# A change to a kernel

A Trainium2 kernel in raw Bass. Each change is traced through the code before it is run; then its result is given, and at the end why.

## The inputs

From the reference program:

~~~python
D_MODEL = 2048
BATCH = 1
SEQ = 256
DEPTH = 1
GRID_W = 64
NA_HEADS = 8
NA_HEAD_DIM = 128
NA_WIDTH = NA_HEADS * NA_HEAD_DIM
NA_MAX_ROWS = 8
NA_COLS = 16
S5_GROUP = 16
S5_GROUPS = 64
S5_WIDTH = S5_GROUP * S5_GROUPS
S5_STATE = 64
D_FF = 256 * (-(-8 * D_MODEL // (3 * 256)))
IN_COLS = 3 * NA_WIDTH + S5_WIDTH + 2 * D_MODEL
LN_EPS = 1e-5
DEEPNORM_ALPHA = (2.0 * DEPTH) ** 0.25
DEEPNORM_BETA = (8.0 * DEPTH) ** -0.25
kernel_name = "hybrid_natten_s5_gated_deepnorm"
_drawn_inputs = setup_inputs
def setup_inputs(seed: int = 0) -> dict:
    key = jax.random.key(seed)
    ks = jax.random.split(key, 32)
    f32 = jnp.float32
    L = DEPTH
    nrm = lambda k, shape, sc: jax.random.normal(k, shape, f32) * sc
    n = jnp.arange(S5_STATE, dtype=f32)
    return {
        "x": nrm(ks[0], (BATCH, SEQ, D_MODEL), 1.0),
        "w_in": nrm(ks[1], (L, D_MODEL, IN_COLS), D_MODEL ** -0.5),
        "b_gate": nrm(ks[2], (L, 2 * D_MODEL), 0.02),
        "na_rpb": nrm(ks[3], (L, NA_HEADS, 2 * NA_MAX_ROWS - 1, 2 * NA_COLS - 1), 0.1),
        "w_na_out": nrm(ks[4], (L, NA_WIDTH, D_MODEL), NA_WIDTH ** -0.5),
        "s5_a_re": -0.5 + nrm(ks[5], (L, 2, S5_GROUPS, S5_STATE), 0.01),
        "s5_a_im": math.pi * n + nrm(ks[6], (L, 2, S5_GROUPS, S5_STATE), 0.01),
        "s5_log_dt": jax.random.uniform(ks[7], (L, 2, S5_GROUPS), f32, math.log(1e-3), math.log(1e-1)),
        "s5_b_re": nrm(ks[8], (L, 2, S5_GROUPS, S5_STATE, S5_GROUP), (2 * S5_GROUP) ** -0.5),
        "s5_b_im": nrm(ks[9], (L, 2, S5_GROUPS, S5_STATE, S5_GROUP), (2 * S5_GROUP) ** -0.5),
        "s5_c_re": nrm(ks[10], (L, 2, S5_GROUPS, S5_GROUP, S5_STATE), (2 * S5_STATE) ** -0.5),
        "s5_c_im": nrm(ks[11], (L, 2, S5_GROUPS, S5_GROUP, S5_STATE), (2 * S5_STATE) ** -0.5),
        "s5_d": nrm(ks[12], (L, S5_GROUPS, S5_GROUP), 1.0),
        "w_glu": nrm(ks[13], (L, S5_WIDTH, S5_WIDTH), S5_WIDTH ** -0.5),
        "b_glu": nrm(ks[14], (L, S5_WIDTH), 0.02),
        "w_s5_out": nrm(ks[15], (L, S5_WIDTH, D_MODEL), S5_WIDTH ** -0.5),
        "w_out": nrm(ks[16], (L, D_MODEL, D_MODEL), DEEPNORM_BETA * D_MODEL ** -0.5),
        "ln1_g": 1.0 + nrm(ks[17], (L, D_MODEL), 0.02),
        "ln1_b": nrm(ks[18], (L, D_MODEL), 0.02),
        "w_ffn_gate": nrm(ks[19], (L, D_MODEL, D_FF), D_MODEL ** -0.5),
        "w_ffn_up": nrm(ks[20], (L, D_MODEL, D_FF), D_MODEL ** -0.5),
        "w_ffn_down": nrm(ks[21], (L, D_FF, D_MODEL), DEEPNORM_BETA * D_FF ** -0.5),
        "ln2_g": 1.0 + nrm(ks[22], (L, D_MODEL), 0.02),
        "ln2_b": nrm(ks[23], (L, D_MODEL), 0.02),
    }
def setup_inputs(seed=0):
    import zlib
    import numpy as np
    out = dict(_drawn_inputs(seed))
    spreads = {}
    factors = {'b_gate': 52.792,
     'na_rpb': 8.0,
     's5_a_re': 64.0,
     's5_a_im': 60.592,
     's5_log_dt': 62.0,
     's5_b_re': 64.0,
     's5_b_im': 64.0,
     's5_c_re': 64.0,
     's5_c_im': 64.0,
     'b_glu': 56.612,
     'ln1_g': 2.712,
     'ln1_b': 2.726,
     'ln2_g': 8.015,
     'ln2_b': 8.153}
    for name, (base, spread) in spreads.items():
        noise = np.random.default_rng([zlib.crc32(name.encode()), seed]).standard_normal(out[name].shape)
        drawn = base * np.exp(spread * noise) if base else spread * noise
        out[name] = __import__('jax').numpy.asarray(drawn.astype(out[name].dtype))
    for name, factor in factors.items():
        out[name] = (out[name] * factor).astype(out[name].dtype)
    return out
~~~

## The kernel

This version passes the check below. Parts that the changes do not touch are left out, as marked.

~~~python
from contextlib import ExitStack
import numpy as np
import concourse.bass as bass
from concourse import mybir
F32 = mybir.dt.float32
F32R = mybir.dt.float32r
I32 = mybir.dt.int32
ALU = mybir.AluOpType
ACT = mybir.ActivationFunctionType
AX = mybir.AxisListType
P = 128
T = 256
TT = T // P
D = 2048
KD = D // P
HEADS = 8
# ... lines 17 to 22 stand in the diff
KS = SW // P
GROUPS = 64
GC = 16
NS = 64
DFF = 5632
KF = DFF // P
EPS = 1e-5
# ... lines 30 to 35 stand in the diff
SPL = 3
PER_F = 12
TILES = 8
AT = 8
# ... lines 40 to 46 stand in the diff
H_NA1 = H_LOOP + PER_F * HEADS
# ... lines 48 to 51 left out
H_FF = H_WO + 4 * (KD // 2)
H_DN = H_FF + 4 * KF
H_END = H_DN + 4 * (KF // 2)
N_U, N_V, N_LOOP = 0, 8, 12
# ... lines 56 to 60 left out
U_ORDER = [(0, 0), (1, 0), (2, 0), (0, 1), (1, 1), (2, 1)] + [(n, h) for n in range(3, KS) for h in range(2)]
# ... lines 62 to 67 stand in the diff
MAGIC = 12582912.0
# ... lines 69 to 76 stand in the diff
        def at(name, shape, dt, kb):
            return nc.alloc_sbuf_tensor_at(name, shape, dt, offset=B0 + int(kb * 1024))
        def sem(name):
            return ctx.enter_context(nc.semaphore(name))
        raw = at("raw", [P, RAW, HC], F32, 0)
        whi = at("whi", [P, SPL, HC], F32R, 16)
# ... lines 83 to 90 stand in the diff
        act8a = at("act8a", [P, KS, 2, T], F32R, 74)
        u = at("u", [P, KS, T], F32, 90)
# ... lines 93 to 119 stand in the diff
        lnrow = at("lnrow", [P, 2, D], F32, 178)
        ev = at("ev", [P, 4, T], F32, 194)
        ev2 = at("ev2", [P, 4, T], F32, 198)
        hT = at("hT", [P, 2, 2, T], F32, 202)
# ... lines 124 to 129 stand in the diff
        uv_copied, loop_copied, res_added = sem("uv_copied"), sem("loop_copied"), sem("res_added")
        x_landed = [sem(f"x_landed{i}") for i in range(XP)]
        x_hi, x_lo = sem("x_hi"), sem("x_lo")
        col_landed, par_landed = sem("col_landed"), sem("par_landed")
# ... lines 134 to 148 stand in the diff
        ga_sig, gs_sig, na_gated = sem("ga_sig"), sem("gs_sig"), sem("na_gated")
        glu_sig, glu_y, glu_hi, glu_lo = (sem(n) for n in ("glu_sig", "glu_y", "glu_hi", "glu_lo"))
        so_gated, mix_ready, mix_hi, mix_lo = sem("so_gated"), sem("mix_ready"), sem("mix_hi"), sem("mix_lo")
        xtok_landed, ln1_landed, ln2_landed = sem("xtok_landed"), sem("ln1_landed"), sem("ln2_landed")
# ... lines 153 to 188 left out
        def _(sp):
            def load(m, c):
                if not (isinstance(m, int) and 12 * m + c < RAW):
                    sp.wait_ge(lo_ready, 12 * m + (c - RAW + 1))
# ... lines 193 to 224 stand in the diff
                passes(k, False)
            passes(HEADS // 2 - 1, True)
            for c in range(H_NA1, H_S5O + KD):
# ... lines 228 to 248 left out
            for i in LN2_STORES:
                if i in LN2_DVE:
                    sp.wait_ge(ln2_dve, LN2_DVE.index(i) + 1)
                else:
                    sp.wait_ge(ln2_pool, LN2_POOL.index(i) + 1)
                t, b = i // 4, slice(i % 4 * 512, i % 4 * 512 + 512)
                sp.dma_start(out[t * P:(t + 1) * P, b], hp[:, t, b]).then_inc(stored, 16)
            sp.wait_ge(stored, 16 * len(LN2_STORES))
# ... lines 257 to 278 stand in the diff
                ins.then_inc(tab_step, 1)
# ... lines 280 to 285 left out
            def cmul(ore, oim, are, aim, bre, bim, n):
                t1, t2 = (b[:, 0:GROUPS * min(n, 4)].rearrange("p (g n) -> p g n", n=min(n, 4)) for b in big)
# ... lines 288 to 341 left out
            def products(f, p, i):
                s = TILES * f + i
                pool.wait_ge(z_ready, 2 * s + 2)
                if i >= 4 or not (isinstance(f, int) and f == 0):
                    pool.wait_ge(y_done, 2 * f + i // 4)
                zc, e, o = z[:, i % 2, :, :], E[:, i % 4, :, :], prod[:, i % 4, :, :]
                for j in range(2):
# ... lines 349 to 388 stand in the diff
                one_pass(k, 0)
                one_pass(k, 1)
# ... lines 391 to 404 left out
        def _(act):
# ... lines 406 to 414 left out
            for i in range(XP):
                act.wait_ge(x_landed[i], 16)
# ... lines 417 to 436 stand in the diff
                for f in range(2):
                    act.dma_start(vcur[:, f, :, :], v_dram[:, DH * f:DH * f + DH].rearrange("(t p) n -> p t n", p=P)
                                  ).then_inc(v_staged[f], 16)
            def table_rev(k, p, i):
                s = TILES * (2 * k + p) + i
# ... lines 442 to 447 stand in the diff
                for t in range(TT):
                    act.activation(S[:, t, :], S[:, t, :], ACT.Exp, bias=sm[:, 1, t:t + 1],
                                   accum_out=sm[:, 2, t:t + 1]).then_inc(exp_ready, 1)
# ... lines 451 to 459 left out
            def loop_copy(k, p, o):
                f = 2 * k + p
                act.wait_ge(w_used, PER_F * f + (H_LOOP + 2 * o + 2))
                src = ps[bank_of(N_LOOP + o)][:, 0:T].rearrange("p (o n) -> p o n", o=1)
                if o < 2:
                    if not (isinstance(f, int) and f < 2):
                        act.wait_ge(sc_ready, f - 1)
                    dst = qk[:, p, o:o + 1, :]
                else:
                    g = ga if o < 4 else gs
                    dst = g[:, bass.ds(2 * f + o % 2, 1), :]
                act.activation(dst, src, ACT.Copy).then_inc(loop_copied, 1)
            def one_pass(k, p, first):
                c0 = H_LOOP + PER_F * p
                for j in range(PER_F):
                    split_hi(2 * k, c0 + j)
                    if j == 1 and not first:
# ... lines 477 to 484 stand in the diff
                        stage_v01()
                    if j == 11:
                        pt_copy(2 * k + p)
                    if j == 1 and not first:
# ... lines 489 to 497 stand in the diff
                one_pass(k, 0, False)
                one_pass(k, 1, False)
            act.wait_ge(col_landed, 16)
            loop_copy(HEADS // 2 - 1, 1, 5)
            for j in range(8):
                split_hi(0, H_NA1 + j)
                if j == 0:
                    attn_hi(HEADS - 1)
                if j == 5:
                    act.wait_ge(fin_step, 2 * KS)
                    uf = u[:, :, :]
# ... lines 509 to 560 left out
            def gate(m, i, c):
                act.wait_ge(w_used, 12 * m + (H_FF + c + 1))
                if not isinstance(m, int) or m > 0:
                    act.wait_ge(mid_ready, 3 * m + i - 2)
# ... lines 565 to 571 stand in the diff
                if g >= 2:
                    act.wait_ge(hT_lo, g - 1)
                for e in range(2):
                    t = 2 * g + e
                    act.activation(hT[:, g % 2, e, :], ps[4 + g % 4][:, e * T:(e + 1) * T], ACT.Identity,
                                   scale=col[:, 40 + t:41 + t], bias=col[:, 56 + t:57 + t]).then_inc(hT_f32, 1)
# ... lines 578 to 614 left out
        def _(dve):
# ... lines 616 to 619 left out
            def low(o, full, hi, s):
                dve.tensor_tensor(o, full, hi.bitcast(F32), ALU.subtract).then_inc(s, 1)
# ... lines 622 to 691 left out
            def first_entries():
# ... lines 693 to 699 left out
                step(dve.memset(base_all[:, :, O_B + BT], 0.0))
                put(O_B + 1, CY)
# ... lines 702 to 707 stand in the diff
                low(act16[:, 2 * i:2 * i + 2, 1, :], xraw[:, 2 * i:2 * i + 2, :], act16[:, 2 * i:2 * i + 2, 0, :], x_lo)
                if i in X_TO_W and X_TO_W[i] < 3:
# ... lines 710 to 717 stand in the diff
                    if j == 3:
                        dve.wait_ge(par_landed, 16)
# ... lines 720 to 725 stand in the diff
                        dve.tensor_copy(vout[:, t, :], ps[bank_of(N_V + t)][:, :]).then_inc(uv_copied, 1)
            def v_last():
                dve.wait_ge(w_used, H_V + 16)
# ... lines 729 to 731 left out
            def turn(k, p, i):
# ... lines 733 to 748 left out
                for j in range(2):
                    dve.tensor_tensor_scan(z[:, i % 2, j, :], r, wz[:, j, :], 0.0, ALU.mult, ALU.add).then_inc(z_ready, 1)
            def finish(f, p):
# ... lines 752 to 758 stand in the diff
                dve.tensor_tensor(uf, ft, ps[YB][:, T:2 * T][:, ::-1].rearrange("p (o n) -> p o n", o=1), ALU.add
# ... lines 760 to 766 stand in the diff
                dve.scalar_tensor_tensor(out=S[:, :, :], in0=ps[AB][:, :].rearrange("p (t n) -> p t n", t=TT), scalar=SCALE,
                                         in1=bm[:, p, :, :], op0=ALU.mult, op1=ALU.add).then_inc(soft_step, 1)
                dve.wait_ge(soft_step, 3 * f + 1)
# ... lines 770 to 786 stand in the diff
                    split_lo(2 * k, c0 + j)
                    if j == 1 and first:
                        v_last()
                    if j == 4 and not first:
                        finish(2 * k + p - 1, 1 - p)
                    if j == 2 and not first:
# ... lines 793 to 800 stand in the diff
            one_pass(0, 0, True)
            one_pass(0, 1, False)
# ... lines 803 to 958 left out
        def _(pe):
# ... lines 960 to 1002 left out
            def s5_in(k, p, i):
                f = 2 * k + p
# ... lines 1005 to 1029 stand in the diff
                f = 2 * k + p
# ... lines 1031 to 1033 left out
                for t in range(TT):
                    mm = pe.matmul(ps[AB][:, t * T:(t + 1) * T], qk[:, p, 0, t * P:(t + 1) * P], qk[:, p, 1, :],
                                   start=True, stop=True)
# ... lines 1037 to 1045 stand in the diff
                    for t in range(TT):
                        mm = pe.transpose(ps[TB][:, (b * TT + t) * P:(b * TT + t + 1) * P], S[:, t, b * P:(b + 1) * P],
# ... lines 1048 to 1057 left out
            def one_pass(k, p, first):
                for j in range(PER_F):
                    o = j // 2
                    n = N_LOOP + o
                    if j % 2 == 0:
                        if first and o < 3:
                            wait_bank(n)
                        else:
                            pe.wait_ge(loop_copied, 6 * (2 * k + p) + (o - 2))
                    c = H_LOOP + PER_F * p + j
                    wait_split(2 * k, c)
                    prod_a(2 * k, c, act16, 8 * (j % 2), 8, ps[bank_of(n)], j % 2 == 0, j % 2 == 1)
# ... lines 1070 to 1080 stand in the diff
                    if j == 9:
                        transposes(k, p)
                    if j == 11:
                        attend(2 * k + p, k, p)
# ... lines 1085 to 1092 left out
            for j in range(24):
# ... lines 1094 to 1097 left out
                wait_split(0, h)
# ... lines 1099 to 1105 stand in the diff
                if j == 0:
                    pe.wait_ge(glu_lo, KS)
# ... lines 1108 to 1162 left out
def kernel(**inputs):
# ... lines 1164 to 1181 left out
    wstream = np.concatenate([kind_a(u)[[2 * n + h for n, h in U_ORDER]], kind_b(v), loop, na[:8], kind_a(a["w_glu"][0]), na[8:],
                              kind_a(a["w_s5_out"][0]), kind_b(a["w_out"][0]), ff, kind_b(a["w_ffn_down"][0])])
    x = a["x"][0]
    xT = x.T.reshape(KD, P, T).transpose(1, 0, 2)
    def states(m):
# ... lines 1187 to 1218 stand in the diff
    args = {n: nc.dram_tensor(n, v.shape, F32, kind="ExternalInput").ap() for n, v in arrays.items()}
    out = nc.dram_tensor("out", (T, D), F32, kind="ExternalOutput").ap()
    build(nc, out=out, **args)
    r = run_bass_kernel_spmd(nc, [arrays], core_ids=[0])
    return r.results[0]["out"].reshape(1, T, D)
~~~

## The check

Each version is built for the chip and then run in the instruction-level simulator with its race detector on. The run must end, and the outputs must be finite and agree with the reference within bounds. A version can fail by a data race, a semaphore race, a deadlock, NaN or inf, wrong values, a read of memory that it has not written, or a refusal by the build. The simulator fills memory that was never written with NaN and refuses most reads of bytes that still belong to an earlier tile.

## Change 1, to the kernel above

~~~diff
--- before.py
+++ after.py
@@ -17,6 +17,7 @@
 DH = 128
 GRID_W = 64
 ROWS = T // GRID_W
+NA_ROWS = 8
 WIN = 16
 NW = HEADS * DH
 SW = 1024
@@ -30,6 +31,7 @@
 ALPHA = 2.0 ** 0.25
 SCALE = DH ** -0.5
 X_TO_W = {0: 0, 3: 1, 5: 2, 7: 3}
+LAG = 2
 XP = 8
 HC = 1024
 RAW = 4
@@ -40,7 +42,6 @@
 BT = 16
 BASE = 3 * AT + 2 * BT + 4
 O_A, O_B, O_R, O_KR, O_KI, O_NKI = 0, 3 * AT, BASE - 4, BASE - 3, BASE - 2, BASE - 1
-PACK = 512 + 2 * TILES * 32 + 1
 H_U = 0
 H_V = H_U + 2 * KS
 H_LOOP = H_V + 2 * KS
@@ -62,6 +63,7 @@
 FF_ORDER = [(0, 0), (1, 0), (2, 0), (3, 0), (0, 1), (1, 1), (2, 1), (3, 1), (4, 0), (4, 1), (5, 0), (5, 1)]
 LN2_DVE, LN2_POOL = [0, 1, 2, 4, 5], [3, 6, 7]
 LN2_STORES = [0, 3, 1, 2, 6, 4, 7, 5]
+U_EVAC = [i + LAG for i, (_, h) in enumerate(U_ORDER) if h == 1]
 EXP_C = [1 / 2, 1 / 6, 1 / 24, 1 / 120, 1 / 720, 1 / 5040]
 SIN_C = [-1 / 6, 1 / 120, -1 / 5040, 1 / 362880, -1 / 39916800, 1 / 6227020800]
 COS_C = [-1 / 2, 1 / 24, -1 / 720, 1 / 40320, -1 / 3628800, 1 / 479001600]
@@ -69,8 +71,7 @@
 LN2_HI, LN2_LO = 0.693359375, -2.12194440e-4
 TWO_PI = [6.28125, 0.0019340515136718750, 1.2556659146753e-06]
 BU_SLOT = [0, 1, 3, 4, 5, 7, 8, 9]
-LAG = 2
-def build(nc, wstream, xT, xtok, pack, params, bias, cols, lnrows, out):
+def build(nc, wstream, xT, xtok, b_rows, c_rows, params, bias, cols, lnrows, out):
     ctx = ExitStack()
     with ctx:
         B0 = (nc.sbuf_base + 63) // 32 * 32
@@ -83,8 +84,7 @@
         wlo = at("wlo", [P, SPL, HC], F32R, 28)
         act16 = at("act16", [P, KD, 2, T], F32R, 40)
         ident = at("ident", [P, P], F32, 72)
-        mask = at("mask", [P, GRID_W], F32, 72.5)
-        col = at("col", [P, 72], F32, 72.75)
+        col = at("col", [P, 80], F32, 72.75)
         stats = at("stats", [P, TT, 4, 6], F32, 73.125)
         lnm = at("lnm", [P, TT, 5], F32, 73.375)
         eps1 = at("eps1", [P, 1], F32, 73.5)
@@ -93,27 +93,35 @@
         ga = at("ga", [P, KD, T], F32, 98)
         gs = at("gs", [P, KD, T], F32, 114)
         xraw = at("xraw", [P, KD, T], F32, 98)
-        base_all = at("base_all", [P, GROUPS, BASE], F32, 114)
-        scratch = at("scratch", [P, 32, GROUPS], F32, 185)
-        vout = at("vout", [P, TT, 512], F32, 108)
+        cm_all = at("cm_all", [P, KS, 3, TILES, 32], F32, 98)
+        vout = at("vout", [P, TT, 512], F32, 122)
+        ctmp = at("ctmp", [P, 2, 2 * TILES, 32], F32, 126)
+        b_all = at("b_all", [P, KS, 512], F32, 74)
+        b_lo_all = at("b_lo_all", [P, KS, 512], F32R, 74)
+        b_hi_all = at("b_hi_all", [P, KS, 512], F32R, 133.75)
+        u_all = at("u_all", [P, KS, 2, T], F32R, 149.75)
+        c_all = at("c_all", [P, KS, 512], F32, 165.75)
+        scratch = at("scratch", [P, 32, GROUPS], F32, 181.75)
+        base_all = at("base_all", [P, GROUPS, BASE], F32, 190)
         base = at("base", [P, 2, TILES, BASE], F32, 130)
-        pk = at("pk", [P, 2, PACK], F32, 133.75)
-        cmat = at("cmat", [P, 2, TILES, 3, 32], F32, 142)
-        ctmp = at("ctmp", [P, 2, TILES, 32], F32, 148)
-        ucur = at("ucur", [P, 2, 2, T], F32, 150)
-        vcur = at("vcur", [P, 2, TT, DH], F32, 154)
-        qk = at("qk", [P, 2, 2, T], F32, 156)
-        bm = at("bm", [P, 2, TT, T], F32, 160)
-        S = at("S", [P, TT, T], F32, 164)
-        PT = at("PT", [P, TT, T], F32, 166)
-        sm = at("sm", [P, 4, TT], F32, 168)
-        fin_t = at("fin_t", [P, T], F32, 204.5)
-        E = at("E", [P, 4, 2, T], F32, 168.5)
-        tt12 = at("tt12", [P, 2, 2, P], F32, 176.5)
-        m12 = at("m12", [P, 2, 2, T], F32, 178.5)
-        wz = at("wz", [P, 2, T], F32, 182.5)
-        z = at("z", [P, 2, 2, T], F32, 184.5)
-        prod = at("prod", [P, 4, 4, T], F32, 188.5)
+        b3 = at("b3", [P, 2, 4, 256], F32R, 133.75)
+        u3 = at("u3", [P, 2, 4, T], F32R, 141.75)
+        b3_f32 = at("b3_f32", [P, 2, 4, 256], F32, 133.75)
+        u3_f32 = at("u3_f32", [P, 2, 4, T], F32, 141.75)
+        cmat = at("cmat", [P, 2, 3, TILES, 32], F32, 149.75)
+        vcur = at("vcur", [P, 2, TT, DH], F32, 155.75)
+        qk = at("qk", [P, 2, 2, T], F32, 157.75)
+        bm = at("bm", [P, 2, TT, T], F32, 161.75)
+        S = at("S", [P, TT, T], F32, 165.75)
+        PT = at("PT", [P, TT, T], F32, 167.75)
+        sm = at("sm", [P, 4, TT], F32, 169.75)
+        E = at("E", [P, 4, 2, T], F32, 170)
+        tt12 = at("tt12", [P, 2, 2, P], F32, 178)
+        m12 = at("m12", [P, 2, 2, T], F32, 180)
+        wz = at("wz", [P, 2, T], F32, 184)
+        z = at("z", [P, 2, 2, T], F32, 186)
+        prod = at("prod", [P, 4, 4, T], F32, 190)
+        fin_t = at("fin_t", [P, T], F32, 206)
         act8b = at("act8b", [P, KS, 2, T], F32R, 130)
         mid = at("mid", [P, KF, 2, T], F32R, 74)
         hp = at("hp", [P, TT, D], F32, 162)
@@ -124,6 +132,9 @@
         ps = [ctx.enter_context(nc.psum_tensor(f"bank{i}", [P, 512], F32)) for i in range(8)]
         BU0, YB, AB, TB = 3, 5, 6, 7
         base_dram = nc.dram_tensor("base_dram", [P, GROUPS, BASE], F32, kind="Internal").ap()
+        b_dram = nc.dram_tensor("b_dram", [P, KS, 2, 512], F32, kind="Internal").ap()
+        u_dram = nc.dram_tensor("u_dram", [P, KS, 2, T], F32, kind="Internal").ap()
+        cm_dram = nc.dram_tensor("cm_dram", [P, KS, 3 * TILES * 32], F32, kind="Internal").ap()
         v_dram = nc.dram_tensor("v_dram", [T, NW], F32, kind="Internal").ap()
         raw_landed = [sem(f"raw_landed{i}") for i in range(RAW)]
         hi_ready, lo_ready, w_used = sem("hi_ready"), sem("lo_ready"), sem("w_used")
@@ -134,15 +145,19 @@
         const_step = sem("const_step")
         par_step, par_done, tab_step, base_stored = sem("par_step"), sem("par_done"), sem("tab_step"), sem("base_stored")
         v_stored = [sem("v_stored0"), sem("v_stored1")]
-        pk_staged = [sem("pk_staged0"), sem("pk_staged1")]
+        b_landed, b_hi, b_lo, b_stored = sem("b_landed"), sem("b_hi"), sem("b_lo"), sem("b_stored")
+        u_hi, u_lo, u_stored = sem("u_hi"), sem("u_lo"), sem("u_stored")
+        c_landed, cm_step, cm_neg, cm_stored = sem("c_landed"), sem("cm_step"), sem("cm_neg"), sem("cm_stored")
+        cm_staged, u3_staged = [sem("cm_staged0"), sem("cm_staged1")], [sem("u3_staged0"), sem("u3_staged1")]
+        b3_staged = [sem("b3_staged_fwd"), sem("b3_staged_bwd")]
         base_staged = [sem("base_staged0"), sem("base_staged1")]
         v_staged = [sem("v_staged0"), sem("v_staged1")]
         bias_staged = [sem("bias_staged0"), sem("bias_staged1")]
-        ucur_ready, bu_ready, bu_read = sem("ucur_ready"), sem("bu_ready"), sem("bu_read")
+        bu_ready, bu_read = sem("bu_ready"), sem("bu_read")
         w_turned, z_ready = sem("w_turned"), sem("z_ready")
         tab_prod, tab_half, tab_ready = sem("tab_prod"), sem("tab_half"), sem("tab_ready")
-        prod_ready, y_done, c_step, fin_step = sem("prod_ready"), sem("y_done"), sem("c_step"), sem("fin_step")
-        bias_ready, sc_ready, soft_step, exp_ready = sem("bias_ready"), sem("sc_ready"), sem("soft_step"), sem("exp_ready")
+        prod_ready, y_done, fin_step = sem("prod_ready"), sem("y_done"), sem("fin_step")
+        sc_ready, soft_step, exp_ready, sum_inv = sem("sc_ready"), sem("soft_step"), sem("exp_ready"), sem("sum_inv")
         p_ready, tr_ready, pt_ready, pv_done = sem("p_ready"), sem("tr_ready"), sem("pt_ready"), sem("pv_done")
         att_hi, att_lo = sem("att_hi"), sem("att_lo")
         gelu_done, ys_hi, ys_lo = sem("gelu_done"), sem("ys_hi"), sem("ys_lo")
@@ -193,32 +208,54 @@
                 sp.dma_start(raw[:, c % RAW, :], wstream[bass.ds(12 * m + c, 1), :, :].rearrange("o p n -> p (o n)")
                              ).then_inc(raw_landed[c % RAW], 16)
             def stage(f, p):
-                sp.dma_start(pk[:, p, :], pack[bass.ds(f, 1), :, :].rearrange("o p n -> p (o n)")).then_inc(pk_staged[p], 16)
-                sp.dma_start(base[:, p, :, :], base_dram[:, bass.ds(TILES * f, TILES), :]).then_inc(base_staged[p], 16)
-                sp.dma_start(vcur[:, p, :, :], v_dram[:, bass.ds(DH * f, DH)].rearrange("(t p) n -> p t n", p=P)
-                             ).then_inc(v_staged[p], 16)
+                for r, h in enumerate((0, 1, 0)):
+                    sp.dma_start(u3_f32[32 * r:32 * r + 32, p, :, :], u_dram[:, bass.ds(f, 1), h, :]
+                                 .rearrange("(q p) o n -> p q (o n)", p=32)).then_inc(u3_staged[p], 16)
+                sp.dma_start(cmat[:, p, :, :, :].rearrange("p a b c -> p (a b c)"), cm_dram[:, bass.ds(f, 1), :]
+                             .rearrange("p o n -> p (o n)")).then_inc(cm_staged[p], 16)
                 sp.dma_start(bm[:, p, :, :], bias[bass.ds(f, 1), :, :].rearrange("o p (t n) -> p (o t) n", t=TT)
                              ).then_inc(bias_staged[p], 16)
+                if not (isinstance(f, int) and f < 2):
+                    sp.dma_start(base[:, p, :, :], base_dram[:, bass.ds(TILES * f, TILES), :]).then_inc(base_staged[p], 16)
+                    sp.dma_start(vcur[:, p, :, :], v_dram[:, bass.ds(DH * f, DH)].rearrange("(t p) n -> p t n", p=P)
+                                 ).then_inc(v_staged[p], 16)
+            def stage_b(f, d):
+                for r, h in enumerate((0, 0, 1)):
+                    sp.dma_start(b3_f32[32 * r:32 * r + 32, d, :, :], b_dram[:, bass.ds(f, 1), h, 256 * d:256 * d + 256]
+                                 .rearrange("(q p) o n -> p q (o n)", p=32)).then_inc(b3_staged[d], 16)
             for i in range(XP):
                 sp.dma_start(xraw[:, 2 * i:2 * i + 2, :], xT[:, 2 * i:2 * i + 2, :]).then_inc(x_landed[i], 16)
                 if i in X_TO_W:
                     load(0, X_TO_W[i])
+            sp.dma_start(b_all[:, :, :], b_rows).then_inc(b_landed, 16)
+            sp.dma_start(c_all[:, :, :], c_rows).then_inc(c_landed, 16)
             sp.dma_start(col[:, :], cols).then_inc(col_landed, 16)
             for c in range(RAW, 12):
                 load(0, c)
-            for f in range(2):
-                sp.dma_start(pk[:, f, :], pack[f, :, :]).then_inc(pk_staged[f], 16)
-                sp.dma_start(bm[:, f, :, :], bias[f, :, :].rearrange("p (t n) -> p t n", t=TT)).then_inc(bias_staged[f], 16)
             for c in range(12, H_LOOP):
                 load(0, c)
             def passes(k, last):
                 for p in range(2):
                     for j in range(PER_F):
-                        if j == 10 and not (p == 0 and isinstance(k, int) and k == 0) and not (p == 1 and last):
-                            sp.wait_ge(fin_step, 2 * (2 * k + p))
-                            sp.wait_ge(att_lo, 2 * k + p)
+                        first = p == 0 and isinstance(k, int) and k == 0
+                        if j == 2 and not first:
+                            sp.wait_ge(bu_ready, TILES * (2 * k + p))
+                            stage_b(2 * k + p, 1)
+                        if j == 10 and not (p == 1 and last):
+                            if not first:
+                                sp.wait_ge(fin_step, 2 * (2 * k + p))
+                                sp.wait_ge(att_lo, 2 * k + p)
                             stage(2 * k + p + 1, 1 - p)
+                        if j == 11 and not (p == 1 and last):
+                            sp.wait_ge(bu_ready, TILES * (2 * k + p) + 4)
+                            stage_b(2 * k + p + 1, 0)
                         load(2 * k, H_LOOP + PER_F * p + j)
+            sp.wait_ge(b_stored, 32)
+            sp.wait_ge(u_stored, 16 * KS)
+            stage_b(0, 0)
+            stage_b(0, 1)
+            sp.wait_ge(cm_stored, 16 * (KS // 2))
+            stage(0, 0)
             sp.wait_ge(base_stored, 16)
             passes(0, False)
             with sp.Fori(1, HEADS // 2 - 1) as k:
@@ -257,22 +294,15 @@
         @block.gpsimd
         def _(pool):
             pool.memset(ident[:, :], 0.0).then_inc(const_step, 1)
-            pool.memset(mask[:, :], 0.0).then_inc(const_step, 1)
             pool.memset(eps1[:, :], EPS).then_inc(const_step, 1)
-            pool.wait_ge(const_step, 3)
+            pool.wait_ge(const_step, 2)
             pool.affine_select(out=ident[:, :], in_=ident[:, :], compare_op=ALU.not_equal, fill=1.0, base=0,
                                pattern=[[-1, P]], channel_multiplier=1).then_inc(const_step, 1)
-            for hf in range(2):
-                lo = mask[64 * hf:64 * hf + 64, 0:GRID_W - WIN]
-                hi = mask[64 * hf:64 * hf + 64, WIN:GRID_W]
-                pool.wait_ge(const_step, 4 + 2 * hf)
-                pool.affine_select(out=lo, in_=lo, compare_op=ALU.is_ge, fill=-1e30, base=WIN // 2,
-                                   pattern=[[1, GRID_W - WIN]], channel_multiplier=-1).then_inc(const_step, 1)
-                pool.wait_ge(const_step, 5 + 2 * hf)
-                pool.affine_select(out=hi, in_=hi, compare_op=ALU.is_gt, fill=-1e30, base=WIN // 2 - WIN,
-                                   pattern=[[-1, GRID_W - WIN]], channel_multiplier=1).then_inc(const_step, 1)
-            pool.wait_ge(const_step, 8)
             pool.dma_start(scratch[:, 0:3, :], params).then_inc(par_landed, 16)
+            for n in range(KS):
+                pool.wait_ge(b_hi, n + 1)
+                pool.tensor_tensor(b_lo_all[:, n, :], b_all[:, n, :], b_hi_all[:, n, :].bitcast(F32), ALU.subtract
+                                   ).then_inc(b_lo, 1)
             pool.wait_ge(par_done, 1)
             done = [0]
             def step(ins):
@@ -349,40 +379,17 @@
                     pool.tensor_tensor(o[:, 2 * j:2 * j + 2, :], zc, e[:, j:j + 1, :].to_broadcast([P, 2, T]), ALU.mult
                                        ).then_inc(prod_ready, 1)
                 pool.wait_ge(prod_ready, 2 * s + 2)
-            def c_matrices(f, p):
-                c = pk[:, p, 512:512 + 2 * TILES * 32].rearrange("p (i r n) -> p i r n", i=TILES, r=2)
-                kr, ki, nki = (base[:, p, :, o:o + 1].to_broadcast([P, TILES, 32]) for o in (O_KR, O_KI, O_NKI))
-                t1, t2 = ctmp[:, 0, :, :], ctmp[:, 1, :, :]
-                n = 7 * f
-                pool.tensor_tensor(t1, c[:, :, 0, :], kr, ALU.mult).then_inc(c_step, 1)
-                pool.tensor_tensor(t2, c[:, :, 1, :], ki, ALU.mult).then_inc(c_step, 1)
-                pool.wait_ge(c_step, n + 2)
-                pool.tensor_tensor(cmat[:, p, :, 0, :], t1, t2, ALU.subtract).then_inc(c_step, 1)
-                pool.tensor_tensor(cmat[:, p, :, 2, :], t2, t1, ALU.subtract).then_inc(c_step, 1)
-                pool.wait_ge(c_step, n + 4)
-                pool.tensor_tensor(t1, c[:, :, 0, :], nki, ALU.mult).then_inc(c_step, 1)
-                pool.tensor_tensor(t2, c[:, :, 1, :], kr, ALU.mult).then_inc(c_step, 1)
-                pool.wait_ge(c_step, n + 6)
-                pool.tensor_tensor(cmat[:, p, :, 1, :], t1, t2, ALU.subtract).then_inc(c_step, 1)
-                pool.wait_ge(c_step, n + 7)
             def one_pass(k, p):
                 f = 2 * k + p
-                pool.wait_ge(pk_staged[p], 16 * k + 16)
                 if not (isinstance(f, int) and f < 2):
                     pool.wait_ge(base_staged[p], 16 * k)
-                if not (isinstance(f, int) and f < 2):
-                    pool.wait_ge(fin_step, 2 * f - 2)
                 table(f, p, 0)
                 table(f, p, 1)
-                c_matrices(f, p)
-                pool.wait_ge(bias_staged[p], 16 * k + 16)
-                b = bm[:, p, :, :].rearrange("p t (r c) -> p (t r) c", c=GRID_W)
-                pool.tensor_tensor(b, b, mask[:, :].rearrange("p (o c) -> p o c", o=1).to_broadcast([P, TT * ROWS, GRID_W]),
-                                   ALU.add).then_inc(bias_ready, 1)
                 for i in range(TILES):
                     if i + 2 < TILES:
                         table(f, p, i + 2)
                     products(f, p, i)
+            pool.wait_ge(cm_step, 24)
             one_pass(0, 0)
             one_pass(0, 1)
             with pool.Fori(1, HEADS // 2) as k:
@@ -417,20 +424,37 @@
                 act.activation(act16[:, 2 * i:2 * i + 2, 0, :], xraw[:, 2 * i:2 * i + 2, :], ACT.Copy).then_inc(x_hi, 1)
                 if i in X_TO_W and X_TO_W[i] < 3:
                     split_hi(0, X_TO_W[i])
+            act.wait_ge(b_landed, 16)
             for c in range(3, H_LOOP):
                 split_hi(0, c)
+                if c - 3 < KS:
+                    act.activation(b_hi_all[:, c - 3, :], b_all[:, c - 3, :], ACT.Copy).then_inc(b_hi, 1)
+                if c == 14:
+                    act.wait_ge(b_lo, KS)
+                    act.dma_start(b_dram[:, :, 0, :], b_hi_all[:, :, :].bitcast(F32)).then_inc(b_stored, 16)
+                    act.dma_start(b_dram[:, :, 1, :], b_lo_all[:, :, :].bitcast(F32)).then_inc(b_stored, 16)
+                if c - 1 in U_EVAC:
+                    t = U_EVAC.index(c - 1)
+                    act.wait_ge(uv_copied, t + 1)
+                    act.activation(u_all[:, t, 0, :], u[:, t, :], ACT.Copy).then_inc(u_hi, 1)
+                if c - 3 in U_EVAC:
+                    t = U_EVAC.index(c - 3)
+                    act.wait_ge(u_lo, t + 1)
+                    act.dma_start(u_dram[:, t, :, :], u_all[:, t, :, :].bitcast(F32)).then_inc(u_stored, 16)
+                if c in (18, 21, 24, 27):
+                    g = (c - 18) // 3
+                    act.wait_ge(cm_step, 6 * g + 3)
+                    act.activation(cm_all[:, 2 * g:2 * g + 2, 2, :, :], cm_all[:, 2 * g:2 * g + 2, 0, :, :], ACT.Copy,
+                                   scale=-1.0).then_inc(cm_neg, 1)
+                if c in (20, 23, 26, 29):
+                    g = (c - 20) // 3
+                    act.wait_ge(cm_step, 6 * g + 6)
+                    act.wait_ge(cm_neg, g + 1)
+                    act.dma_start(cm_dram[:, 2 * g:2 * g + 2, :],
+                                  cm_all[:, 2 * g:2 * g + 2, :, :, :].rearrange("p f a b c -> p f (a b c)")
+                                  ).then_inc(cm_stored, 16)
                 if c == H_V + 12:
                     store_v(0)
-            def stage_u(k, p):
-                f = 2 * k + p
-                if isinstance(f, int) and f == 0:
-                    act.wait_ge(uv_copied, KS)
-                if not (isinstance(f, int) and f < 2):
-                    act.wait_ge(bu_ready, TILES * f - TILES)
-                src = u[:, bass.ds(f, 1), :]
-                act.activation(ucur[:, p, 0:1, :], src, ACT.Copy).then_inc(ucur_ready, 1)
-                act.wait_ge(ucur_ready, 2 * f + 1)
-                act.activation(ucur[:, p, 1, :], ucur[:, p, 0, ::-1], ACT.Copy).then_inc(ucur_ready, 1)
             def stage_v01():
                 for b in range(2):
                     act.wait_ge(v_stored[b], 16)
@@ -442,6 +466,11 @@
                 act.wait_ge(tab_half, s + 1)
                 act.activation(E[:, i % 4, 0, 0:P], E[:, i % 4, 0, T - 1:P - 1:-1], ACT.Copy).then_inc(tab_ready, 1)
                 act.activation(E[:, i % 4, 1, 0:P], E[:, i % 4, 1, T - 1:P - 1:-1], ACT.Copy, scale=-1.0).then_inc(tab_ready, 1)
+            def softmax_norm(k, p):
+                f = 2 * k + p
+                act.wait_ge(sum_inv, f + 1)
+                for t in range(TT):
+                    act.activation(S[:, t, :], S[:, t, :], ACT.Copy, scale=sm[:, 3, t:t + 1]).then_inc(p_ready, 1)
             def softmax_exp(k, p):
                 f = 2 * k + p
                 act.wait_ge(soft_step, 3 * f + 3)
@@ -477,8 +506,6 @@
                         loop_copy(*((k, 0) if p else (k - 1, 1)), 5)
                     if j >= 1 + LAG and (j - 1 - LAG) % 2 == 0:
                         loop_copy(k, p, (j - 1 - LAG) // 2)
-                    if j == 0:
-                        stage_u(k, p)
                     if j == 3 and first:
                         store_v(1)
                     if j == 7 and first:
@@ -489,9 +516,12 @@
                         attn_hi(2 * k + p - 1)
                     if j == 8:
                         softmax_exp(k, p)
+                    if j == 9:
+                        softmax_norm(k, p)
                     for i in range(TILES):
                         if BU_SLOT[i] + LAG - 1 == j:
                             table_rev(k, p, i)
+            act.wait_ge(u_stored, 16 * KS)
             one_pass(0, 0, True)
             one_pass(0, 1, False)
             with act.Fori(1, HEADS // 2) as k:
@@ -565,7 +595,7 @@
                 act.activation(ev[:, i, :], ps[bank_of(N_FF + 2 * i)][:, 0:T], ACT.Silu).then_inc(g_silu, 1)
             for c in range(3):
                 split_hi(0, H_FF + c)
-            act.wait_ge(const_step, 3)
+            act.wait_ge(const_step, 2)
             sd(0)
             for g in range(8):
                 act.wait_ge(hT_psum, g + 1)
@@ -702,6 +732,37 @@
                 put(O_B + BT + 1, SY)
                 put(O_A + AT, CH)
                 dve.tensor_copy(base_all[:, :, O_A + 2 * AT], SH).then_inc(par_done, 1)
+            def u_low(t):
+                dve.wait_ge(u_hi, t + 1)
+                low(u_all[:, t, 1, :], u[:, t, :], u_all[:, t, 0, :], u_lo)
+            c4 = c_all[:, :, :].rearrange("p f (i r n) -> p (f i) r n", i=TILES, r=2)
+            def c_product(n):
+                g, o = divmod(n, 6)
+                t = slice(2 * TILES * g, 2 * TILES * g + 2 * TILES)
+                cr, ci = c4[:, t, 0, :], c4[:, t, 1, :]
+                kr, ki = (v[:, t].rearrange("p (i o) -> p i o", o=1).to_broadcast([P, 2 * TILES, 32]) for v in (KR, KI))
+                t1, t2 = ctmp[:, 0, :, :], ctmp[:, 1, :, :]
+                f1, f2 = (v.rearrange("p (f i) n -> p f i n", f=2) for v in (t1, t2))
+                if n == 0:
+                    dve.wait_ge(c_landed, 16)
+                    dve.wait_ge(x_hi, XP)
+                    dve.wait_ge(x_lo, XP)
+                if n > 0:
+                    dve.wait_ge(cm_step, n)
+                if o == 0:
+                    i = dve.tensor_tensor(t1, cr, kr, ALU.mult)
+                elif o == 1:
+                    i = dve.tensor_tensor(t2, ci, ki, ALU.mult)
+                elif o == 2:
+                    i = dve.tensor_tensor(cm_all[:, 2 * g:2 * g + 2, 0, :, :], f1, f2, ALU.subtract)
+                elif o == 3:
+                    i = dve.tensor_tensor(t1, cr, ki, ALU.mult)
+                elif o == 4:
+                    i = dve.tensor_tensor(t2, ci, kr, ALU.mult)
+                else:
+                    i = dve.scalar_tensor_tensor(out=cm_all[:, 2 * g:2 * g + 2, 1, :, :], in0=f1, scalar=-1.0, in1=f2,
+                                                 op0=ALU.mult, op1=ALU.subtract)
+                i.then_inc(cm_step, 1)
             parts = {3: time_steps, 5: decays, 7: sines, 9: cosines, 11: gains, 13: first_entries}
             for i in range(XP):
                 dve.wait_ge(x_hi, i + 1)
@@ -710,8 +771,13 @@
                     split_lo(0, X_TO_W[i])
             for j in range(3, H_V + LAG):
                 split_lo(0, j)
-                if j >= LAG and U_ORDER[j - LAG][1] == 1:
-                    t = U_ORDER[j - LAG][0]
+                if j - 2 in U_EVAC:
+                    u_low(U_EVAC.index(j - 2))
+                if j >= 16:
+                    c_product(2 * (j - 16))
+                    c_product(2 * (j - 16) + 1)
+                if j in U_EVAC:
+                    t = U_EVAC.index(j)
                     dve.wait_ge(w_used, j - LAG + 1)
                     dve.tensor_copy(u[:, t, :], ps[bank_of(N_U + t)][:, 0:T]).then_inc(uv_copied, 1)
                 if j in parts:
@@ -720,6 +786,11 @@
                     parts[j]()
             for j in range(LAG, 16):
                 split_lo(0, H_V + j)
+                if H_V + j - 2 in U_EVAC:
+                    u_low(U_EVAC.index(H_V + j - 2))
+                if j < 12:
+                    c_product(2 * j)
+                    c_product(2 * j + 1)
                 if j == 8 + LAG:
                     dve.wait_ge(w_used, H_V + 8)
                     for t in range(TT):
@@ -752,7 +823,7 @@
                 dve.wait_ge(y_done, 2 * f + 2)
                 uf = u[:, bass.ds(f, 1), :]
                 ft = fin_t[:, :].rearrange("p (o n) -> p o n", o=1)
-                dve.scalar_tensor_tensor(out=ft, in0=uf, scalar=pk[:, p, PACK - 1:PACK],
+                dve.scalar_tensor_tensor(out=ft, in0=uf, scalar=col[:, bass.ds(72 + f, 1)],
                                          in1=ps[YB][:, 0:T].rearrange("p (o n) -> p o n", o=1), op0=ALU.mult,
                                          op1=ALU.add).then_inc(fin_step, 1)
                 dve.wait_ge(fin_step, 2 * f + 1)
@@ -760,7 +831,7 @@
                                   ).then_inc(fin_step, 1)
             def softmax_max(k, p):
                 f = 2 * k + p
-                dve.wait_ge(bias_ready, f + 1)
+                dve.wait_ge(bias_staged[p], 16 * k + 16)
                 dve.wait_ge(sc_ready, f + 1)
                 if not (isinstance(f, int) and f == 0):
                     dve.wait_ge(tr_ready, f)
@@ -770,17 +841,15 @@
                 dve.tensor_reduce(sm[:, 0, :], S[:, :, :], AX.X, ALU.max).then_inc(soft_step, 1)
                 dve.wait_ge(soft_step, 3 * f + 2)
                 dve.tensor_scalar(sm[:, 1, :], sm[:, 0, :], -1.0, None, ALU.mult).then_inc(soft_step, 1)
-            def softmax_norm(k, p):
+            def softmax_inverse(k, p):
                 f = 2 * k + p
                 dve.wait_ge(exp_ready, 2 * f + 2)
-                dve.reciprocal(sm[:, 3, :], sm[:, 2, :]).then_inc(p_ready, 1)
-                dve.wait_ge(p_ready, 3 * f + 1)
-                for t in range(TT):
-                    dve.tensor_scalar(S[:, t, :], S[:, t, :], sm[:, 3, t:t + 1], None, ALU.mult).then_inc(p_ready, 1)
+                dve.reciprocal(sm[:, 3, :], sm[:, 2, :]).then_inc(sum_inv, 1)
             def attn_low(f):
                 dve.wait_ge(att_hi, f + 1)
                 low(act8a[:, bass.ds(f, 1), 1, :], ps[AB][:, 0:T].rearrange("p (o n) -> p o n", o=1),
                     act8a[:, bass.ds(f, 1), 0, :], att_lo)
+            dve.wait_ge(col_landed, 16)
             def one_pass(k, p, first):
                 c0 = H_LOOP + PER_F * p
                 for j in range(PER_F):
@@ -793,8 +862,8 @@
                         attn_low(2 * k + p - 1)
                     if j == 7:
                         softmax_max(k, p)
-                    if j == 9:
-                        softmax_norm(k, p)
+                    if j == 8:
+                        softmax_inverse(k, p)
                     for i in range(TILES):
                         if BU_SLOT[i] + LAG == j:
                             turn(k, p, i)
@@ -1005,25 +1074,26 @@
                 s = TILES * f + i
                 d, q = i // 4, i % 4
                 if i == 0:
-                    pe.wait_ge(pk_staged[p], 16 * k + 16)
-                    pe.wait_ge(ucur_ready, 2 * f + 2)
+                    pe.wait_ge(u3_staged[p], 48 * k + 48)
+                if q == 0:
+                    pe.wait_ge(b3_staged[d], 48 * f + 48)
                 if not (isinstance(s, int) and s < 2):
                     pe.wait_ge(bu_read, 2 * s - 2)
-                rows = slice(32 * q, 32 * q + 32)
+                ut = u3[0:96, p, q, ::-1] if d else u3[0:96, p, q, :]
                 for c in range(2):
-                    o = (2 * d + c) * P
-                    mm = pe.matmul(ps[BU0 + i % 2][:, c * T:(c + 1) * T], pk[rows, p, o:o + P], ucur[rows, p, d, :],
+                    mm = pe.matmul(ps[BU0 + i % 2][:, c * T:(c + 1) * T], b3[0:96, d, q, c * P:(c + 1) * P], ut,
                                    start=True, stop=True)
                 mm.then_inc(bu_ready, 1)
-            def s5_out(f, p, d):
+            def s5_out(f, k, p, d):
                 pe.wait_ge(prod_ready, 16 * f + (8 * d + 8))
-                pe.wait_ge(c_step, 7 * f + 7)
+                if d == 0:
+                    pe.wait_ge(cm_staged[p], 16 * k + 16)
                 if d == 0 and not (isinstance(f, int) and f == 0):
                     pe.wait_ge(fin_step, 2 * f)
                 for e in range(4):
                     for q in range(4):
                         mm = pe.matmul(ps[YB][32 * q:32 * q + 32, d * T:(d + 1) * T],
-                                       cmat[:, p, 4 * d + q, (0, 1, 1, 2)[e], :], prod[:, q, e, :],
+                                       cmat[:, p, (0, 1, 1, 2)[e], 4 * d + q, :], prod[:, q, e, :],
                                        start=e == 0, stop=e == 3)
                 mm.then_inc(y_done, 1)
             def scores(k, p):
@@ -1037,9 +1107,9 @@
                 mm.then_inc(sc_ready, 1)
             def transposes(k, p):
                 f = 2 * k + p
-                pe.wait_ge(p_ready, 3 * f + 3)
+                pe.wait_ge(p_ready, 2 * f + 2)
                 if isinstance(f, int) and f == 0:
-                    pe.wait_ge(const_step, 4)
+                    pe.wait_ge(const_step, 3)
                 else:
                     pe.wait_ge(pt_ready, f)
                 for b in range(TT):
@@ -1070,11 +1140,11 @@
                     if not first:
                         f1, k1, p1 = before(k, p)
                         if j == 1:
-                            s5_out(f1, p1, 1)
+                            s5_out(f1, k1, p1, 1)
                     if j == 5:
                         scores(k, p)
                     if j == 8:
-                        s5_out(2 * k + p, p, 0)
+                        s5_out(2 * k + p, k, p, 0)
                     for i in range(TILES):
                         if BU_SLOT[i] == j:
                             s5_in(k, p, i)
@@ -1099,7 +1169,7 @@
                 prod_a(0, h, act8b if 8 <= j < 16 else act8a, 0, 8, ps[bank_of(n)], True, True,
                        last_head if j == 0 else None)
                 if j == 2:
-                    s5_out(HEADS - 1, 1, 1)
+                    s5_out(HEADS - 1, HEADS // 2 - 1, 1, 1)
             for j in range(KD):
                 wait_bank(N_S5O + j)
                 wait_split(0, H_S5O + j)
@@ -1187,32 +1257,29 @@
         return m.reshape(2, KS, 4, 2, NS).transpose(3, 4, 1, 0, 2).reshape(P, GROUPS)
     log_dt = np.broadcast_to(a["s5_log_dt"][0][:, :, None], (2, GROUPS, NS))
     params = np.stack([states(a["s5_a_re"][0]), states(a["s5_a_im"][0]), states(log_dt)], axis=1)
-    pack = np.zeros((KS, P, PACK), np.float32)
-    for ri, name in enumerate(("s5_b_re", "s5_b_im")):
-        b = a[name][0].reshape(2, KS, 4, 2, NS, GC)
+    b_rows = np.zeros((4, 2, GC, KS, 2, 2, 2, NS), np.float32)
+    c_rows = np.zeros((2, NS, KS, 2, 4, 2, 2, GC), np.float32)
+    for ri in range(2):
+        b = a[("s5_b_re", "s5_b_im")[ri]][0].reshape(2, KS, 4, 2, NS, GC)
+        c = a[("s5_c_re", "s5_c_im")[ri]][0].reshape(2, KS, 4, 2, GC, NS)
         for g in range(2):
-            dst = pack[:, :, 0:512].reshape(KS, 4, 2, GC, 2, 2, 2, NS)
-            dst[:, :, g, :, :, ri, g, :] = b[:, :, :, g].transpose(1, 2, 4, 0, 3)
-            pack[:, :, 0:512] = dst.reshape(KS, P, 512)
-    for ri, name in enumerate(("s5_c_re", "s5_c_im")):
-        c = a[name][0].reshape(2, KS, 4, 2, GC, NS)
-        dst = pack[:, :, 512:1024].reshape(KS, 2, NS, 2, 4, 2, 2, GC)
-        for g in range(2):
-            dst[:, g, :, :, :, ri, g, :] = c[:, :, :, g].transpose(1, 4, 0, 2, 3)
-        pack[:, :, 512:1024] = dst.reshape(KS, P, 512)
-    pack[:, :, 1024] = a["s5_d"][0].reshape(KS, P)
-    rpb = np.pad(a["na_rpb"][0], ((0, 0), (0, 0), (GRID_W - WIN, GRID_W - WIN)))
-    slide = np.lib.stride_tricks.sliding_window_view(rpb, GRID_W, axis=2)[:, :, ::-1]
-    bias = np.empty((HEADS, 2, GRID_W, TT, ROWS, GRID_W), np.float32)
+            b_rows[:, g, :, :, :, ri, g, :] = b[:, :, :, g].transpose(2, 4, 1, 0, 3)
+            c_rows[g, :, :, :, :, ri, g, :] = c[:, :, :, g].transpose(4, 1, 0, 2, 3)
+    b_rows = b_rows.reshape(P, KS, 512)
+    c_rows = c_rows.reshape(P, KS, 512)
+    rpb = a["na_rpb"][0]
+    bias = np.full((HEADS, 2, GRID_W, TT, ROWS, GRID_W), -1e30, np.float32)
     for t in range(TT):
         for rl in range(2):
-            for i in range(ROWS):
-                bias[:, rl, :, t, i, :] = slide[:, i - (2 * t + rl) + 7]
+            row = NA_ROWS - 1 - (2 * t + rl)
+            for qc in range(GRID_W):
+                c0 = min(max(qc - WIN // 2, 0), GRID_W - WIN)
+                bias[:, rl, qc, t, :, c0:c0 + WIN] = rpb[:, row:row + ROWS, c0 - qc + WIN - 1:c0 - qc + 2 * WIN - 1]
     bias = bias.reshape(HEADS, P, TT * T)
     cols = np.concatenate([a["b_gate"][0].reshape(32, P), a["b_glu"][0].reshape(8, P), a["ln1_g"][0].reshape(KD, P),
-                           a["ln1_b"][0].reshape(KD, P)]).T
+                           a["ln1_b"][0].reshape(KD, P), a["s5_d"][0].reshape(KS, P)]).T
     lnrows = np.stack([a["ln1_g"][0], a["ln1_b"][0], a["ln2_g"][0], a["ln2_b"][0]])
-    arrays = {"wstream": wstream, "xT": xT, "xtok": x, "pack": pack, "params": params, "bias": bias, "cols": cols,
+    arrays = {"wstream": wstream, "xT": xT, "xtok": x, "b_rows": b_rows, "c_rows": c_rows, "params": params, "bias": bias, "cols": cols,
               "lnrows": lnrows}
     arrays = {n: np.ascontiguousarray(v) for n, v in arrays.items()}
     nc = bacc.Bacc("TRN2", target_bir_lowering=False, num_devices=1)
~~~

### Trace

1. The hunks in order.
- Constants: `NA_ROWS`, `LAG` moved up, `U_EVAC` added, `PACK` and `mask` gone, `col` widened to 80 columns.
- New DRAM `b_dram`, `u_dram`, `cm_dram`; new semaphores `b_*`, `u_*`, `c_landed`, `cm_*`, `u3_staged`, `b3_staged`, `sum_inv`.
- SP: `stage` loads `u3`, `cmat`, `bm`; new `stage_b`; loads of `b_all`, `c_all`.
- Pool: mask and `c_matrices` removed; `b_lo_all` subtract; wait `cm_step` 24.
- ACT: hi copies, stores, negation into `cm_all`, `softmax_norm`; `stage_u` removed.
- DVE: `u_low`, `c_product`, `softmax_inverse`; `finish` reads `col`.
- PE: `s5_in` over 96 rows of `b3`/`u3`; `s5_out` waits `cm_staged`; counts of `p_ready`, `const_step`.
- Host: `b_rows`, `c_rows`, masked `bias`, `s5_d` in `cols`.

2. Space and aliases (KiB). `col` is 320 B from 72.75, ending 73.06, below `stats` at 73.125. `cm_all` is 8·3·8·32·4 = 24 KiB, 98–122; `vout` 122–126; `ctmp` 126–130; `c_all` 165.75–181.75; `scratch` 181.75–189.75. BASE = 24+32+4 = 60, so `base_all` is 15360 B, 190–205. `prod` 190–206; `fin_t` ends at 207·1024 = 211968 B. The passing layout ended at 206·1024 = 210944 B (`hT`), so the top grows by 1024 B. The Trainium skill's page "SBUF — State Buffer" gives about 208 KiB usable, 212992 B, leaving roughly 1 KiB less alignment. It fits.

3. `U_EVAC`: the entries with h = 1 stand at indices 3, 4, 5, 7, 9, 11, 13, 15, giving [5, 6, 7, 9, 11, 13, 15, 17], with n = 0..7 in order, so `t` equals the tile. H_V = 16, H_LOOP = 32. `u_low` runs at j = 7, 8, 9, 11, 13, 15, 17 in the first loop and at H_V+3 (19−2 = 17) in the second: 8 increments. `c_product` gives n = 0..3 at j = 16, 17 and 4..23 at j = 2..11: 24, equal to the Pool wait.

4. Cross waits in the prologue. ACT at c = 6 waits `uv_copied` 1, given by DVE at j = 5; `u_low(0)` at j = 7 waits `u_hi` 1; ACT at c = 8 waits `u_lo` 1. ACT c = 18 waits `cm_step` 3, given at DVE j = 17; c = 20 waits 6 (chunk 18); c = 27 waits 21 (n = 20, chunk 26); c = 29 waits 24 (chunk 27). Each giver is an earlier chunk, so no cycle. `cm_all` over `xraw` is closed by `x_hi`, `x_lo` ≥ XP at n = 0. `KR`, `KI` come from `gains` at j = 11 in lines left out.

5. Overwrites of the prologue buffers. `b3`, `u3` (133.75–149.75) land on `b_hi_all`: `sp.wait_ge(b_stored, 32)` precedes. `cmat`, `vcur`, `bm` land on `u_all`: SP waits `u_stored` 128, and ACT gains `act.wait_ge(u_stored, 16 * KS)` for `qk` and `stage_v01`. `E`, `tt12` lie on `c_all`: Pool waits `cm_step` 24. `S` on `c_all` is DVE after DVE with that wait at each n. `ga`/`gs` lie on `cm_all`: the copy with o = 2 follows PE's `s5_in(0,0,0)`, which waits `u3_staged[0]`, issued after `cm_stored` 64. `prod` on `base_all` follows `z_ready`, whose chain passes through `u3_staged[0]`; `stage(0, 0)` stands before `sp.wait_ge(base_stored, 16)`.

6. Staging counts. `u3_staged[p]`: f = 0 gives 48, PE waits 48k+48 = 48; f = 2 reaches 96 at k = 1; f = 7 reaches 192 at k = 3. `b3_staged[1]`: `stage_b(f,1)` waits `bu_ready` 8f, the last backward tile of f−1; PE waits 48f+48. `b3_staged[0]`: `stage_b(f+1,0)` waits 8f+4, after tile 3 of f. Each new batch is issued after PE has passed the earlier wait. `stage(f+1)` waits `fin_step` 2f, after `y_done` of f−1, which frees `cmat` and `u3` of that slot. `stage(1,1)` at j = 10 needs no wait beyond step 5. `base_staged` keeps 16k and `v_staged` 16k+16. Is there a cycle? SP at j = 2 waits `bu_ready` 8f, made at PE's j = 9 of the previous pass from chunks already issued; PE needs `b3_staged[1]` only at j = 5. None forms.

7. The product. Rows are b (hi, hi, lo) against u (hi, lo, hi): the three split terms. `(q p)` puts source partition 32q+p at free index q, matching the old `rows`. Columns `256*d + c*P` equal the old `(2d+c)*P`. `b_rows` axes (q, g, gc, ks, d, ri, g, ns) match the transpose (2,4,1,0,3). `cm_all` slots: 0 = cr·kr − ci·ki, 1 = −cr·ki − ci·kr, 2 = negation: as before. Bias column offset c − qc + 15 equals the old slide (63 − qc + c − 48); the window clamp gives 16 columns in 0..30.

8. Softmax. `p_ready` now has 2 increments per head and PE waits 2f+2. `softmax_norm` waits `sum_inv` f+1, which follows `exp_ready` 2f+2; the next reciprocal follows `tr_ready`. `const_step`: two memsets, select gives 3; ACT's 2 covers `eps1`. `dve.wait_ge(col_landed, 16)` covers `col[:, 72+f]`.

9. Operand legality. Who writes `u3` and `b3`, the F32R names the matmul reads? No instruction does. The bytes come by DMA under `u3_f32` and `b3_f32`, separate F32 tensors at the same offsets. The Trainium skill's page "DMA: Bandwidth & Descriptors" states that an F32R destination always counts as a cast and is GpSimd only; the alias steps round that. All other F32R operands (`whi`, `act16`) are written by an engine under their own name. Do the two names count as one memory for the simulator and builder? The Trainium skill does not say. The bytes themselves are written and ordered by `u3_staged`, `b3_staged`, and aliasing by offset is how this kernel reuses space, but always with a write under the new name. Also new: `u3[0:96, p, q, ::-1]`, a reversed F32R moving operand, where the old code reversed on ACT first; F32R output with 256 columns into one bank; Pool writing F32R `b_lo_all` in place over `b_all`; `scalar_tensor_tensor` with four-dimensional operands `f1`, `f2`, `cm_all[:, 2g:2g+2, 1]`, whose f and i dims do not merge on the output (step 768 against 8·32 = 256 merges i with n only).

10. Weighing. No count or wait in steps 3 to 8 fails. The first thing met is the build, and step 9 holds several new operand forms: the four-dimensional `scalar_tensor_tensor` output, the reversed F32R operand, and F32R tensors fed by an F32 DMA. The scalar form carries immediates, while the three-pattern 3-D layout has none, according to the Trainium skill's page "DVE: scalar operands, raw-bit mode, write accounting and state across instructions"; `f1`, `f2` have three free dims and the passing use in `softmax_max` has two. A refusal there would be certain on every schedule and come before any run. Behind it rank a read of `u3`/`b3` never written under that name, then a possible race on `base_all`. The forecast is a refusal by the build.

Verdict before the run: the build refuses it (chance of passing: 38 in 100).

### Result

The version read memory that it had not written, or went out of bounds.

~~~text
RuntimeError: Attempt to read data for sbuf tensor b3_74 (id: 31) accessed memory that's potentially conflicting with
  - b3_f32_76 (line 79, 
~~~

## Trying a fix

Step 9 raises this fault as an open question. The message answers it: the read names `b3_74` (id 31), the PE operand `b3[0:96, ...]`, and the conflict names `b3_f32_76`, which `stage_b` fills; the text is cut at line 79. `u3` and `u3_f32` repeat the slip in `stage`.

~~~diff
--- before.py
+++ after.py
@@ -107,6 +107,4 @@
         b3 = at("b3", [P, 2, 4, 256], F32R, 133.75)
         u3 = at("u3", [P, 2, 4, T], F32R, 141.75)
-        b3_f32 = at("b3_f32", [P, 2, 4, 256], F32, 133.75)
-        u3_f32 = at("u3_f32", [P, 2, 4, T], F32, 141.75)
         cmat = at("cmat", [P, 2, 3, TILES, 32], F32, 149.75)
         vcur = at("vcur", [P, 2, TT, DH], F32, 155.75)
@@ -210,5 +208,5 @@
             def stage(f, p):
                 for r, h in enumerate((0, 1, 0)):
-                    sp.dma_start(u3_f32[32 * r:32 * r + 32, p, :, :], u_dram[:, bass.ds(f, 1), h, :]
+                    sp.dma_start(u3[32 * r:32 * r + 32, p, :, :].bitcast(F32), u_dram[:, bass.ds(f, 1), h, :]
                                  .rearrange("(q p) o n -> p q (o n)", p=32)).then_inc(u3_staged[p], 16)
                 sp.dma_start(cmat[:, p, :, :, :].rearrange("p a b c -> p (a b c)"), cm_dram[:, bass.ds(f, 1), :]
@@ -222,5 +220,5 @@
             def stage_b(f, d):
                 for r, h in enumerate((0, 0, 1)):
-                    sp.dma_start(b3_f32[32 * r:32 * r + 32, d, :, :], b_dram[:, bass.ds(f, 1), h, 256 * d:256 * d + 256]
+                    sp.dma_start(b3[32 * r:32 * r + 32, d, :, :].bitcast(F32), b_dram[:, bass.ds(f, 1), h, 256 * d:256 * d + 256]
                                  .rearrange("(q p) o n -> p q (o n)", p=32)).then_inc(b3_staged[d], 16)
             for i in range(XP):
~~~

The DMAs now write `b3` and `u3`, the tensors that PE reads, through an F32 view, so the owner matches and both sides of each DMA stay F32 without a cast. Offsets, counts and waits do not move. The main risk is a build that wants F32R matmul operands produced as F32R. A race or wrong value after the first read may also have been hidden. The run is somewhat likelier to pass than fail. Chance of passing: 62 in 100.

The patched version passed the check.

The run confirms that one name for writer and reader satisfies the check and the build; the patched version was not run on a chip. Offsets, waits, counts and bytes moved are unchanged, so the patch mends bookkeeping, not data, and gives up neither order nor any part of the change. Viewing the matmul operands as F32R from F32 tensors would be the other place, not run. The `u3` hunk was not tested alone.

## Why change 1 failed

The rule is the simulator's, stated in the check: most reads of bytes that still belong to another tensor are refused, this matmul's among them, however well a semaphore orders the read. Before the change PE read `pk`, filled by DMA under that name, and `ucur`, written by ScalarE under that name. By the code, the wait for 48 covers all three DMAs of a batch, and the bytes were first rounded under F32R names (`b_hi_all`, `b_lo_all`, `u_all`), so likely only the checker objects; a chip was not run.

The trace in hindsight. Step 9 reached the deciding fact, "No instruction does", and then left the point open, although the check states the refusal and step 9 itself had noted that other aliases come "always with a write under the new name". That made the refusal certain on every schedule.

Step 10 ranked above it a build refusal for the four-dimensional `scalar_tensor_tensor`, the reversed `u3[0:96, p, q, ::-1]` and F32R tensors fed by an F32 DMA. It assumed builder behaviour: the cited page says only that one layout has no immediates, not that this form is refused. The first two stand unchanged in the patched version, and the third stands there as an F32 view; the build accepted them all. The suspected race of `prod` on `base_all` also stands unchanged there and was not reported. Step 9 also misnamed one form: it listed an "F32R output" for the matmul in `s5_in`, but the banks `ps` are declared F32, and only the operands `b3` and `u3` are F32R.

To carry over. When a change places two tensors on one SBUF offset, for a second dtype or to reuse the space, check that the last write of the bytes before each read goes under the name that the reader uses; a dtype view of one tensor keeps that name. A refusal that follows from a stated rule of the check ranks above a guessed refusal by the builder.
